# Two-block network: mixers, gated feed-forward layers, eight-expert mixture, 256 tokens

A Trainium2 kernel in Tile, and a series of changes to it. Each change is traced through the code, then its result is given.

The kernel keeps 256 tokens as two 128-row tiles and runs feed-forward, attention, convolution, state-space and gated-linear-attention layers, followed by a mixture of eight experts. Weights arrive by DMA as 2048-column `raw` tiles. Unless `split` is false, `weights` splits each into a high and a low F32R part, and `mm3` sums three matmuls per product in PSUM. Activations come from rotating tags, with twelve `f4` slots of 1024 columns and ten `f2` slots of 512. PSUM is divided into two `acc`, three `mm` and one `tr` tile. Tile draws the semaphores from the tiles' reads and writes, and the generators in `later` are advanced by `pump` between feed-forward blocks.

## The inputs

The reference program's inputs, by name, type and shape:

~~~text
x: float32 [1, 256, 1024]
ffn1_w_gate: float32 [2, 1024, 2816]
ffn1_w_up: float32 [2, 1024, 2816]
ffn1_w_down: float32 [2, 2816, 1024]
ffn2_w_gate: float32 [2, 1024, 2816]
ffn2_w_up: float32 [2, 1024, 2816]
ffn2_w_down: float32 [2, 2816, 1024]
norm_pre: float32 [2, 3, 1024]
norm_post: float32 [2, 3, 1024]
ab_w_in: float32 [1, 1024, 2560]
ab_w_out: float32 [1, 1024, 1024]
lru_conv_w: float32 [1, 4, 512]
lru_conv_b: float32 [1, 512]
lru_gate_a_w: float32 [1, 8, 64, 64]
lru_gate_a_b: float32 [1, 8, 64]
lru_gate_x_w: float32 [1, 8, 64, 64]
lru_gate_x_b: float32 [1, 8, 64]
lru_lambda: float32 [1, 512]
c_w_in: float32 [1, 1024, 3072]
c_conv_w: float32 [1, 3, 1024]
c_w_out: float32 [1, 1024, 1024]
c_2: float32 [1, 1024]
mod_w_2: float32 [2, 1024, 6144]
mod_b_2: float32 [2, 6144]
w_in_2: float32 [2, 1024, 2064]
w_out_2: float32 [2, 1024, 1024]
s5_lam_re_2: float32 [2, 32, 64]
s5_lam_im_2: float32 [2, 32, 64]
s5_log_dt_2: float32 [2, 32]
s5_b_re_2: float32 [2, 32, 64, 16]
s5_b_im_2: float32 [2, 32, 64, 16]
s5_c_re_2: float32 [2, 32, 16, 64]
s5_c_im_2: float32 [2, 32, 16, 64]
s5_d_2: float32 [2, 512]
s5_w_glu_2: float32 [2, 512, 512]
s5_b_glu_2: float32 [2, 512]
gla_w_alpha_up_2: float32 [2, 16, 256]
gla_b_alpha_2: float32 [2, 256]
gla_head_gain_2: float32 [2, 512]
ln_mix_g_2: float32 [2, 1024]
ln_mix_b_2: float32 [2, 1024]
ffn_w_gate_2: float32 [1, 1024, 3584]
ffn_w_up_2: float32 [1, 1024, 3584]
ffn_w_down_2: float32 [1, 3584, 1024]
moe_w_router_2: float32 [1, 1024, 8]
moe_b_router_2: float32 [1, 8]
moe_w_gate_2: float32 [1, 8, 1024, 3584]
moe_w_up_2: float32 [1, 8, 1024, 3584]
moe_w_down_2: float32 [1, 8, 3584, 1024]
ln_ffn_g_2: float32 [2, 1024]
ln_ffn_b_2: float32 [2, 1024]
~~~

## The kernel

This version passes the check below. Parts that the changes do not touch are left out, as marked.

~~~python
import math
from contextlib import ExitStack
import concourse.bass as bass
import concourse.tile as tile
from concourse import mybir
from concourse._compat import with_exitstack
from concourse.masks import make_identity
F32 = mybir.dt.float32
F32R = mybir.dt.float32r
I32 = mybir.dt.int32
BF16 = mybir.dt.bfloat16
AF = mybir.ActivationFunctionType
OP = mybir.AluOpType
AX = mybir.AxisListType
D = 1024
S = 256
KT = 8
DFF = 2816
DFF2 = 3584
RMS_EPS = 1e-6
LN_EPS = 1e-5
def blocks_of(n, w=512):
    return [(i, min(w, n - i)) for i in range(0, n, w)]
class Kern:
    def __init__(self, ctx, tc, I):
        self.tc, self.nc, self.I, self.ctx = tc, tc.nc, I, ctx
        p = lambda name, **kw: ctx.enter_context(tc.tile_pool(name=name, **kw))
# ... lines 28 to 39 left out
        self.ident = self.const.tile([128, 128], F32, name="ident")
        make_identity(nc, self.ident)
    def pump(self, n):
        while n and self.later:
            try:
                next(self.later[0])
                n -= 1
            except StopIteration:
                self.later.pop(0)
    def finish(self, gen):
        while gen in self.later:
            self.pump(1)
    def acc(self):
        return self.ps.tile([128, 1024], F32, name="acc", tag="acc", bufs=2)
    def mm(self):
        return self.ps.tile([128, 512], F32, name="mm", tag="mm", bufs=3)
    def tr(self):
        return self.ps.tile([128, 512], F32, name="tr", tag="tr", bufs=1)
    def f4(self, name, dt=F32, shape=(128, 4, S)):
        return self.act.tile(list(shape), dt, name=name, tag="f4", bufs=12)
    def f2(self, name, shape=(128, 512), dt=F32):
        return self.act.tile(list(shape), dt, name=name, tag="f2", bufs=10)
    def weights(self, src, split=True, cols=2048):
        nc = self.nc
        raw = self.wp.tile([128, 2048], F32, name="raw", tag="raw", bufs=4)[:, :cols]
        nc.sync.dma_start(raw, src)
        if not split:
            return raw
        hi = self.wp.tile([128, 2048], F32R, name="whi", tag="whi", bufs=3)[:, :cols]
        lo = self.wp.tile([128, 2048], F32R, name="wlo", tag="wlo", bufs=3)[:, :cols]
        nc.scalar.activation(hi, raw, AF.Copy)
        nc.vector.tensor_tensor(lo, raw, hi, op=OP.subtract)
        return hi, lo
    def mm3(self, out, a, b, start, stop, **kw):
        mm = self.nc.tensor.matmul
        mm(out, lhsT=a[0], rhs=b[0], start=start, stop=False, **kw)
        mm(out, lhsT=a[0], rhs=b[1], start=False, stop=False, **kw)
        mm(out, lhsT=a[1], rhs=b[0], start=False, stop=stop, **kw)
    def rsqrt(self, v, n=1):
        nc = self.nc
        y = self.small.tile([128, 8, n], F32, name="rsq", tag="rsq%d" % n)
        it = self.small.tile([128, n], I32, name="rsi", tag="rsi%d" % n)
# ... lines 82 to 94 left out
    def rms_scale(self, src):
        nc = self.nc
        junk = self.act.tile([128, 1024], BF16, name="junk", tag="junk", bufs=1)
        ss = self.small.tile([128, 1], F32, name="ss", tag="ss")
        v = self.small.tile([128, 1], F32, name="ssv", tag="ssv")
        nc.scalar.activation(junk, src, AF.Square, accum_out=ss)
        nc.vector.tensor_scalar(v, ss, 1.0 / 1024, RMS_EPS, op0=OP.mult, op1=OP.add)
        return self.rsqrt(v)
    def row(self, src):
        g = self.act.tile([128, 1024], F32, name="grow", tag="grow", bufs=3)
        self.nc.sync.dma_start(g, bass.AP(tensor=src.tensor, offset=src.offset, ap=[[0, 128], [1, 1024]]))
        return g
    def xt_tiles(self):
        return [[self.f4(n + str(h), F32R) for n in ("xth", "xtl")] for h in range(2)]
    def transposed(self, src, t, xt, gcols, bcols=None):
        nc = self.nc
        for half in range(2):
            p = self.tr()
            for i in range(4):
                k = 4 * half + i
                nc.tensor.transpose(p[:, 128 * i:128 * i + 128], src[:, 128 * k:128 * k + 128], self.ident)
            xg = self.f2("xg", (128, 4, 128))
            nc.vector.tensor_tensor(xg, p.rearrange("p (k s) -> p k s", k=4),
                                    gcols[:, 4 * half:4 * half + 4].unsqueeze(2).to_broadcast([128, 4, 128]),
                                    op=OP.mult)
            if bcols is not None:
                nc.vector.tensor_tensor(xg, xg, bcols[:, 4 * half:4 * half + 4].unsqueeze(2).to_broadcast([128, 4, 128]),
                                        op=OP.add)
            hi = xt[half][0][:, :, 128 * t:128 * t + 128]
            lo = xt[half][1][:, :, 128 * t:128 * t + 128]
            nc.scalar.activation(hi, xg, AF.Copy)
            nc.vector.tensor_tensor(lo, xg, hi, op=OP.subtract)
    def rows_times(self, xt, width, chunks, out):
        per = 2048 // width
        ps = [self.mm() for _ in range(2)]
        for c, ch in enumerate(chunks):
            hi, lo = self.weights(ch)
            for t in range(2):
                for i in range(per):
                    k = c * per + i
                    cols = slice(i * width, (i + 1) * width)
                    self.mm3(ps[t][:, :width], [x[:, k % 4, 128 * t:128 * t + 128] for x in xt[k // 4]],
                             (hi[:, cols], lo[:, cols]), k == 0, k == KT - 1)
        for t in range(2):
            out(t, ps[t][:, :width])
    def ffn(self, xt, scales, gate, up, down, dff, steps):
        nc = self.nc
        accs = [self.acc() for _ in range(2)]
        blks = blocks_of(dff)
        def hidden(j):
            f0, fw = blks[j]
            n, ci = KT * fw // 2048, KT * f0 // 2048
            sg, hs = {}, {}
            def do_gate(t, p):
                sg[t] = self.f2("sg")[:, :fw]
                nc.scalar.activation(sg[t], p, AF.Silu, scale=scales[t] if scales else 1.0)
            def do_up(t, p):
                hs[t] = self.f2("hs")[:, :fw]
                nc.vector.scalar_tensor_tensor(hs[t], p, scales[t] if scales else 1.0, sg[t],
                                               op0=OP.mult, op1=OP.mult)
            self.rows_times(xt, fw, [gate[ci + i] for i in range(n)], do_gate)
            self.rows_times(xt, fw, [up[ci + i] for i in range(n)], do_up)
            return hs
        def outer(j, hs):
            f0, fw = blks[j]
            n, ci = KT * fw // 2048, KT * f0 // 2048
            nk = fw // 128
            ht = [self.f4(m, F32R) for m in ("hth", "htl")]
            for t in range(2):
                p = self.tr()
                for i in range(nk):
                    nc.tensor.transpose(p[:, 128 * i:128 * i + 128], hs[t][:, 128 * i:128 * i + 128], self.ident)
                pv = p[:, :fw].rearrange("p (k s) -> p k s", k=nk)
                self.split_to([a[:, :nk, 128 * t:128 * t + 128] for a in ht], pv)
            for c in range(n):
                hi, lo = self.weights(down[ci + c])
                for t in range(2):
                    for i in range(2):
                        k = 2 * c + i
                        for h in range(2):
                            cols = slice(1024 * i + 512 * h, 1024 * i + 512 * h + 512)
                            self.mm3(accs[t][:, 512 * h:512 * h + 512],
                                     [x[:, k, 128 * t:128 * t + 128] for x in ht],
                                     (hi[:, cols], lo[:, cols]),
                                     f0 == 0 and k == 0, j == len(blks) - 1 and k == nk - 1)
        hs = hidden(0)
        for j in range(len(blks)):
            nxt = hidden(j + 1) if j + 1 < len(blks) else None
            outer(j, hs)
            self.pump(steps)
            hs = nxt
        return accs
    def out_proj(self, lhs, chunks):
        accs = [self.acc() for _ in range(2)]
        nk = len(lhs)
        for c in range(nk // 2):
            hi, lo = self.weights(chunks[c])
            for t in range(2):
                for i in range(2):
                    k = 2 * c + i
                    for h in range(2):
                        cols = slice(1024 * i + 512 * h, 1024 * i + 512 * h + 512)
                        self.mm3(accs[t][:, 512 * h:512 * h + 512],
                                 [x[:, 128 * t:128 * t + 128] for x in lhs[k]],
                                 (hi[:, cols], lo[:, cols]), k == 0, k == nk - 1)
        return accs
    def post_norm(self, accs, grow, factor):
        nc = self.nc
        for t in range(2):
            r = self.rms_scale(accs[t])
            if factor != 1.0:
                r2 = self.small.tile([128, 1], F32, name="r2", tag="r2")
                nc.vector.tensor_scalar(r2, r, factor, None, op0=OP.mult)
                r = r2
            tmp = self.f4("tmp", shape=(128, 1024))
            nc.vector.scalar_tensor_tensor(tmp, accs[t], r, grow, op0=OP.mult, op1=OP.mult)
            nc.vector.tensor_tensor(self.x[t], self.x[t], tmp, op=OP.add)
    def cols_of(self, xt, chunks, out):
        ps = [self.mm() for _ in range(2)]
        for c, ch in enumerate(chunks):
# ... lines 215 to 222 left out
        for b in range(4):
            out(b, ps[b // 2][:, 256 * (b % 2):256 * (b % 2) + 256])
    def split_to(self, dst, src):
        self.nc.scalar.activation(dst[0], src, AF.Copy)
        self.nc.vector.tensor_tensor(dst[1], src, dst[0], op=OP.subtract)
    def exp_small(self, pool, x, n):
        nc = self.nc
        t = pool.tile([128, 8, n], F32, name="exs", tag="exs%d" % n, bufs=1)
        ki = pool.tile([128, n], I32, name="exi", tag="exi%d" % n, bufs=1)
# ... lines 232 to 245 left out
    def mixer_attn_lru(self, xt, C):
# ... lines 247 to 249 left out
        for j in range(3):
            def put(t, p, j=j):
                nc.scalar.activation(qk[t][:, 512 * j:512 * j + 512] if j < 2 else va[t], p, AF.Copy)
            self.rows_times(xt, 512, [I["abi"][2 * j], I["abi"][2 * j + 1]], put)
# ... lines 254 to 274 left out
        def put_x(b, p):
            nc.scalar.activation(lx[:, b], p, AF.Copy)
        def put_g(b, p):
            nc.scalar.activation(gl[:, b, :], p, AF.Copy)
# ... lines 279 to 281 left out
        for hq in range(2):
            pt0 = [self.f2("pt0", (128, 2, S)) for _ in range(2)]
            pt1 = [self.f2("pt1", (128, 2, 128)) for _ in range(2)]
            for t in range(2):
                w = 128 * (t + 1)
                for s in range(2):
# ... lines 288 to 297 left out
                    mx = self.small.tile([128, 2], F32, name="mx")
                    nc.vector.tensor_reduce(mx, sc, axis=AX.X, op=OP.max, negate=True)
                    sm = self.small.tile([128, 2], F32, name="sm")
                    for i in range(2):
                        nc.scalar.activation(sc[:, i], sc[:, i], AF.Exp, bias=mx[:, i:i + 1], accum_out=sm[:, i:i + 1])
                    rs = self.small.tile([128, 2], F32, name="rs")
# ... lines 304 to 339 left out
        sp = self.small.tile([128, 8, 4], F32, name="sp", bufs=1)
# ... lines 341 to 380 left out
    def log1p_small(self, pool, out, e, n):
        nc = self.nc
        t = pool.tile([128, 4, n], F32, name="l1p", tag="l1p%d" % n, bufs=1)
        nc.vector.tensor_scalar(t[:, 0], e, 2.0, None, op0=OP.add)
        nc.vector.reciprocal(t[:, 0], t[:, 0])
        nc.vector.tensor_tensor(t[:, 0], t[:, 0], e, op=OP.mult)
        nc.vector.tensor_tensor(t[:, 1], t[:, 0], t[:, 0], op=OP.mult)
        nc.vector.tensor_scalar(t[:, 2], t[:, 1], 1.0 / 17, 1.0 / 15, op0=OP.mult, op1=OP.add)
        for m in (13, 11, 9, 7, 5, 3, 1):
            nc.vector.tensor_tensor(t[:, 2], t[:, 2], t[:, 1], op=OP.mult)
            nc.vector.tensor_scalar(t[:, 2], t[:, 2], 1.0 / m, None, op0=OP.add)
        nc.vector.scalar_tensor_tensor(out, t[:, 2], 2.0, t[:, 0], op0=OP.mult, op1=OP.mult)
# ... lines 393 to 399 left out
            def put_c(b, p):
                nc.scalar.activation(gc[:, b], p, AF.Copy)
            def put_x(b, p):
                k = 4 * half + b
                nc.vector.tensor_tensor(z[:, b], gc[:, b], p, op=OP.mult)
                nc.vector.tensor_scalar(cv[:, b], z[:, b], taps[:, 3 * k + 2:3 * k + 3], None, op0=OP.mult)
                for i in (1, 0):
                    nc.vector.scalar_tensor_tensor(cv[:, b, 2 - i:], z[:, b, 0:S - 2 + i], taps[:, 3 * k + i:3 * k + i + 1],
                                                   cv[:, b, 2 - i:], op0=OP.mult, op1=OP.add)
            def put_b(b, p):
                k = 4 * half + b
                nc.vector.tensor_tensor(yy[:, b], cv[:, b], p, op=OP.mult)
                self.split_to([a[:, b] for a in y[half]], yy[:, b])
# ... lines 413 to 415 left out
    def first_block(self, stages=None):
        nc, I, tc = self.nc, self.I, self.tc
        C = self.C
        C["rope"] = self.const.tile([128, 2, 32], F32, name="rope")
        nc.scalar.dma_start(C["rope"], I["rope"])
        C["pre"] = self.const.tile([128, 2, 3, 8], F32, name="pre")
        nc.scalar.dma_start(C["pre"], I["pre"])
        C["lru"] = self.const.tile([128, 32], F32, name="lru")
        nc.scalar.dma_start(C["lru"], I["lru"])
        C["cconv"] = self.const.tile([128, 24], F32, name="cconv")
        nc.scalar.dma_start(C["cconv"], I["cconv"])
        C["hbias"] = self.const.tile([128, 8], F32, name="hbias")
        nc.vector.tensor_scalar(C["hbias"], C["lru"][:, 20:28], 0.5, None, op0=OP.mult)
        C["causal"] = self.const.tile([128, 256], F32, name="causal")
# ... lines 430 to 432 left out
        self.x = [self.res.tile([128, D], F32, name="x%d" % t) for t in range(2)]
        for t in range(2):
            nc.scalar.dma_start(self.x[t], I["x"][128 * t:128 * t + 128, :])
        for l in range(2):
            for part in range(3):
# ... lines 438 to 440 left out
                if part != 1:
# ... lines 442 to 446 left out
                    accs = self.ffn(xt, scales, I["f%dg" % n][l], I["f%du" % n][l], I["f%dd" % n][l], DFF, self.steps)
                    self.post_norm(accs, grow, 0.5)
                else:
                    xt = self.xt_tiles()
                    for t in range(2):
                        r = self.rms_scale(self.x[t])
                        xn = self.f4("xn", shape=(128, 1024))
                        nc.vector.tensor_scalar(xn, self.x[t], r, None, op0=OP.mult)
                        self.transposed(xn, t, xt, C["pre"][:, l, part])
                    accs = (self.mixer_attn_lru if l == 0 else self.mixer_conv)(xt, C)
                    self.post_norm(accs, grow, 1.0)
    def modulation(self, l):
        nc, I, C = self.nc, self.I, self.C
        cols = self.modc[l]
        for v in range(6):
            acc = self.prep.tile([128, 1024], F32, name="macc", tag="p4", bufs=4)
            for c in range(4):
                raw = self.weights(I["modw"][l, v, c], split=False)
                for i in range(2):
                    k = 2 * c + i
                    w = raw[:, 1024 * i:1024 * i + 1024]
                    if k == 0:
                        nc.vector.tensor_scalar(acc, w, C["cact"][:, 0:1], None, op0=OP.mult)
                    else:
                        nc.vector.scalar_tensor_tensor(acc, w, C["cact"][:, k:k + 1], acc, op0=OP.mult, op1=OP.add)
                yield
            if v in (2, 5):
                brow = self.prep.tile([128, 1024], F32, name="brow", tag="p4", bufs=4)[0:1]
                nc.sync.dma_start(brow, I["mod_b"][l, v:v + 1])
                for h in range(2):
                    p = self.mm()[0:1]
                    s_ = slice(512 * h, 512 * h + 512)
                    nc.tensor.matmul(p, lhsT=C["ones"][:, 0:1], rhs=acc[:, s_], start=True, stop=True)
                    nc.vector.scalar_tensor_tensor(brow[:, s_], p, 1.0, brow[:, s_], op0=OP.add, op1=OP.add)
                nc.sync.dma_start(self.gates[l][v // 3:v // 3 + 1], brow)
            else:
                p = self.mm()
                for k in range(8):
                    nc.tensor.matmul(p[:, k:k + 1], lhsT=acc[:, 128 * k:128 * k + 128], rhs=C["ones"][:, 0:1],
                                     start=True, stop=True)
                nc.vector.scalar_tensor_tensor(cols[:, v], p[:, 0:8], 1.0 if v in (1, 4) else 0.0, C["modb"][:, l, v],
                                               op0=OP.add, op1=OP.add)
            yield
    def layer_norm(self, accs, gate, grow, brow):
        nc = self.nc
        ns = []
        for t in range(2):
# ... lines 494 to 496 left out
            st = self.small.tile([128, 2, 6], F32, name="bst")
            for h in range(2):
                nc.vector.bn_stats(st[:, h], z[:, 512 * h:512 * h + 512])
            mv = self.small.tile([128, 2], F32, name="bmv")
            nc.vector.bn_aggr(mv, st)
            v = self.small.tile([128, 1], F32, name="ssv", tag="ssv")
# ... lines 503 to 509 left out
    def reduce_angle(self, dst, src, k):
        nc = self.nc
        nc.vector.tensor_scalar(k, src, 1.0 / (2 * math.pi), None, op0=OP.mult)
        nc.vector.tensor_scalar(k, k, 12582912.0, None, op0=OP.add)
        nc.vector.tensor_scalar(k, k, 12582912.0, None, op0=OP.subtract)
        nc.vector.scalar_tensor_tensor(dst, k, -6.28125, src, op0=OP.mult, op1=OP.add)
        nc.vector.scalar_tensor_tensor(dst, k, -1.9350051879882812e-3, dst, op0=OP.mult, op1=OP.add)
        nc.vector.scalar_tensor_tensor(dst, k, -3.0199159819567e-7, dst, op0=OP.mult, op1=OP.add)
        nc.vector.tensor_scalar(dst, dst, 3.1415925, -3.1415925, op0=OP.min, op1=OP.max)
    def sin_cos(self, sn, cs, ang):
        nc = self.nc
        nc.scalar.activation(sn, ang, AF.Sin)
        nc.scalar.activation(cs, ang, AF.Abs)
        nc.scalar.activation(cs, cs, AF.Sin, bias=self.halfpi, scale=-1.0)
    def s5_prepare(self, l):
        nc, I, C = self.nc, self.I, self.C
        sd = self.sd[l]
        pp = self.prep
        p4 = lambda name, shape=(128, 1024): pp.tile(list(shape), F32, name=name, tag="p4", bufs=4)
        pc = pp.tile([128, 3, 16], F32, name="s5p", bufs=1)
        nc.sync.dma_start(pc, I["s5p"][l])
        lre, lim = pc[:, 0], pc[:, 1]
        w = pp.tile([128, 19, 16], F32, name="s5w", bufs=1)
        tt = lambda o, a, b, op: nc.vector.tensor_tensor(o, a, b, op=op)
        ts = lambda o, a, s1, o1, s2=None, o2=None: nc.vector.tensor_scalar(o, a, s1, s2, op0=o1, **({"op1": o2} if o2 else {}))
        dt = self.exp_small(pp, pc[:, 2], 16)
        tt(w[:, 0], lre, dt, OP.mult)
        tt(w[:, 1], lim, dt, OP.mult)
# ... lines 538 to 546 left out
        gp = pp.tile([128, 2, 16, 5], F32, name="s5g", bufs=1)
        fp = pp.tile([128, 2, 16, 4], F32, name="s5f", bufs=1)
# ... lines 549 to 570 left out
        def times_l(a, dst, src):
            tt(w[:, 14], a[:, 0, :, src], gp[:, 0, :, 1], OP.mult)
            tt(w[:, 15], a[:, 1, :, src], gp[:, 1, :, 1], OP.mult)
            tt(a[:, 0, :, dst], w[:, 14], w[:, 15], OP.subtract)
            tt(w[:, 14], a[:, 0, :, src], gp[:, 1, :, 1], OP.mult)
            tt(w[:, 15], a[:, 1, :, src], gp[:, 0, :, 1], OP.mult)
            tt(a[:, 1, :, dst], w[:, 14], w[:, 15], OP.add)
# ... lines 578 to 600 left out
        for blk in range(4):
            f = lambda a, ri, n: a[:, ri, 4 * blk:4 * blk + 4, :].unsqueeze(3).to_broadcast([128, 4, n, 32])
            def given(which, n):
                bc = self.f2("s5bc", (128, 2, 4, 32))
                nc.sync.dma_start(bc, I["s5bc"][l, blk, :, which])
                return lambda ri: bc[:, ri].unsqueeze(2).to_broadcast([128, 4, n, 32])
            m = given(1, 5)
            tmp = p4("s5t")[:, :640].rearrange("p (j t c) -> p j t c", j=4, t=5)
            E = [p4("s5E%d" % i)[:, :640].rearrange("p (j t c) -> p j t c", j=4, t=5) for i in range(2)]
# ... lines 610 to 621 left out
            T = p4("s5T", (128, 2, 4, 4, 32))
# ... lines 623 to 646 left out
            tt(k2, self.ident.unsqueeze(1).to_broadcast([128, 4, 128]), idd, OP.mult)
            pv = p.rearrange("p (j c) -> p j c", j=4)
            for s in range(4):
                rows = slice(32 * s, 32 * s + 32)
                tt(k2[rows, :, 32 * s:], k2[rows, :, 32 * s:], pv[rows, :, 0:128 - 32 * s], OP.add)
            nc.sync.dma_start(sd[8 + blk // 2][:, 512 * (blk % 2):512 * (blk % 2) + 512],
                              k2.rearrange("p a b -> p (a b)"))
            yield
    def s5_load(self, l, i):
        t = self.f4("s5m", shape=(128, 1024))
        self.nc.sync.dma_start(t, self.sd[l][i])
        return t
    def s5_states(self, l, u2):
        nc = self.nc
        accs = [self.acc() for _ in range(2)]
        cs, sn = (self.s5_load(l, i) for i in (11, 12))
        zr = [self.f4("z%d" % i, shape=(128, 1024)) for i in range(2)]
        for h in range(2):
            for blk in (2 * h, 2 * h + 1):
                tb = self.s5_load(l, blk).rearrange("p (j r c) -> p j r c", j=4, r=2)
                for j in range(4):
                    for ri in range(2):
                        c = 64 * (4 * blk + j)
                        nc.tensor.matmul(accs[ri][:, c:c + 64], lhsT=tb[:, j, ri], rhs=u2[:, 4 * blk + j],
                                         start=True, stop=True)
            s = slice(512 * h, 512 * h + 512)
            dec, tm = self.f2("dec"), self.f2("ztmp")
            nc.sync.dma_start(dec, self.sd[l][10][:, s])
            for ri, op in ((0, OP.add), (1, OP.subtract)):
                nc.vector.tensor_tensor(zr[ri][:, s], accs[ri][:, s], cs[:, s], op=OP.mult)
                nc.vector.tensor_tensor(tm, accs[1 - ri][:, s], sn[:, s], op=OP.mult)
                nc.vector.tensor_tensor(zr[ri][:, s], zr[ri][:, s], tm, op=op)
                nc.vector.tensor_tensor_scan(zr[ri][:, s], dec, zr[ri][:, s], 0.0, op0=OP.mult, op1=OP.add)
        st = [self.f4("st%d" % i, shape=(128, 1024)) for i in range(2)]
        for h in range(2):
            s = slice(512 * h, 512 * h + 512)
            tm = self.f2("ztmp")
            for ri, op in ((0, OP.subtract), (1, OP.add)):
                nc.vector.tensor_tensor(st[ri][:, s], cs[:, s], zr[ri][:, s], op=OP.mult)
                nc.vector.tensor_tensor(tm, sn[:, s], zr[1 - ri][:, s], op=OP.mult)
                nc.vector.tensor_tensor(st[ri][:, s], st[ri][:, s], tm, op=op)
        return [a.rearrange("p (g n) -> p g n", n=64) for a in st]
    def s5_outputs(self, l, u2, st):
        nc = self.nc
        yt = self.f4("yt", shape=(128, 1024))
        yd = self.dram.tile([512, 4, 64], F32, name="yd", tag="yd", bufs=2)
        for h in range(2):
            p = self.mm()
            kk = self.s5_load(l, 8 + h).rearrange("p (g c) -> p g c", g=8)
            for b2 in range(2):
                E = self.s5_load(l, 4 + 2 * h + b2).rearrange("p (r j c) -> p r j c", r=2, j=4)
                for j in range(4):
                    g = 8 * h + 4 * b2 + j
                    o = p[:, 64 * (4 * b2 + j):64 * (4 * b2 + j) + 64]
                    nc.tensor.matmul(o, lhsT=kk[:, 4 * b2 + j], rhs=u2[:, g], start=True, stop=False)
                    for ri in range(2):
                        nc.tensor.matmul(o[:, 1:64], lhsT=E[:, ri, j], rhs=st[ri][:, g, 0:63], start=False, stop=ri == 1)
            nc.scalar.activation(yt[:, 512 * h:512 * h + 512], p, AF.Gelu_apprx_tanh)
            for t in range(4):
                nc.sync.dma_start(yd.rearrange("(g c) t n -> c g t n", c=32)[:, 8 * h:8 * h + 8, t],
                                  yt[32 * t:32 * t + 32, 512 * h:512 * h + 512].rearrange("p (g n) -> p g n", n=64))
        yg = self.f4("yg")
        for h in range(2):
            nc.sync.dma_start(yg[:, 2 * h:2 * h + 2], yd.rearrange("(b p) t n -> p b (t n)", p=128)[:, 2 * h:2 * h + 2])
        return yg
# ... lines 712 to 731 left out
    def gla(self, l, qk, zz, va, sg):
# ... lines 733 to 759 left out
        X = self.f2("Sx", (128, 4, 128))
        for s in range(2):
            nc.gpsimd.memset(Sm[s], 0.0)
        def put(level, lhs, rhs):
            for s in range(2):
                p = self.mm()
                for t in range(2):
                    for hp in range(2):
                        o = slice(256 * hp + 128 * t, 256 * hp + 128 * t + 128)
                        c = 256 * t + 128 * hp
                        nc.tensor.matmul(p[:, c:c + 128], lhsT=lhs[64 * s:64 * s + 64, o], rhs=rhs[64 * s:64 * s + 64, o],
                                         start=True, stop=True)
                nc.vector.copy_predicated(Sm[s], C["masks"][:, level].unsqueeze(1).to_broadcast([128, 4, 128]),
                                          p.rearrange("p (a b) -> p a b", a=4))
        put(7, k, q)
        for lev in range(8):
# ... lines 776 to 779 left out
            R = self.f2("R")
# ... lines 781 to 802 left out
        for t in range(2):
# ... lines 804 to 813 left out
            ss = self.small.tile([128, 4], F32, name="gss")
            junk = self.act.tile([128, 1024], BF16, name="junk", tag="junk", bufs=1)
# ... lines 816 to 828 left out
    def mixer_s5_gla(self, l, xt):
# ... lines 830 to 847 left out
        ud = self.dram.tile([512, 4, 64], F32, name="ud", tag="ud", bufs=2)
        def put_u(b, p):
            nc.scalar.activation(us[:, b].rearrange("p s n -> p n s"), p.rearrange("p (n s) -> p n s", s=4), AF.Copy)
            nc.sync.dma_start(ud[128 * b:128 * b + 128], us[:, b])
# ... lines 852 to 856 left out
        def put_qk(b, p):
            nc.scalar.activation(qk[:, b], p, AF.Copy, scale=0.125 if b < 2 else 1.0)
        self.cols_of(xt, [I["win"][l, 2], I["win"][l, 3]], put_qk)
        def values():
            va = [self.f2("va%d" % t) for t in range(2)]
            def put_v(t, p):
                nc.scalar.activation(va[t], p, AF.Copy)
            self.rows_times(xt, 512, [I["win"][l, 4], I["win"][l, 5]], put_v)
            return va
        def out_gates():
            sg = [self.f2("sg%d" % t) for t in range(2)]
            hg = self.f2("hg")
            nc.sync.dma_start(hg, bass.AP(tensor=I["hgain"].tensor, offset=I["hgain"][l].offset, ap=[[0, 128], [1, 512]]))
            def put_g(t, p):
                th = self.f2("gth")
                nc.scalar.activation(th, p, AF.Tanh, scale=0.5)
                nc.vector.scalar_tensor_tensor(sg[t], th, 1.0, p, op0=OP.add, op1=OP.mult)
                nc.vector.scalar_tensor_tensor(sg[t], sg[t], 0.5, hg, op0=OP.mult, op1=OP.mult)
            self.rows_times(xt, 512, [I["win"][l, 6], I["win"][l, 7]], put_g)
            return sg
# ... lines 877 to 882 left out
    def second_setup(self, layers=(0, 1)):
        nc, I, C = self.nc, self.I, self.C
        for name, shape in (("modb", [128, 2, 6, 8]), ("lncol", [128, 4, 2, 8]), ("bglu", [128, 2, 4]),
                            ("balpha", [128, 2, 2]), ("s5d", [128, 2, 16]), ("cvec", [128, 8])):
            C[name] = self.const.tile(shape, F32, name=name)
            nc.scalar.dma_start(C[name], I[name])
        C["masks"] = self.const.tile([128, 8, 128], mybir.dt.uint8, name="masks")
# ... lines 890 to 892 left out
        C["cact"] = self.const.tile([128, 8], F32, name="cact")
        nc.scalar.activation(C["cact"], C["cvec"], AF.Silu)
        C["hglu"] = self.const.tile([128, 2, 4], F32, name="hglu")
        nc.vector.tensor_scalar(C["hglu"], C["bglu"], 0.5, None, op0=OP.mult)
        C["ones"] = self.const.tile([128, 128], F32, name="ones")
        nc.gpsimd.memset(C["ones"], 1.0)
        C["reset"] = self.const.tile([128, 256], F32, name="reset")
        nc.gpsimd.memset(C["reset"], 1.0)
        nc.gpsimd.memset(C["reset"].rearrange("p (a b) -> p a b", b=64)[:, :, 0:1], 0.0)
        C["count"] = self.const.tile([128, 64], F32, name="count")
        nc.gpsimd.iota(C["count"], pattern=[[1, 64]], base=1, channel_multiplier=0, allow_small_or_imprecise_dtypes=True)
        self.halfpi = self.const.tile([128, 1], F32, name="halfpi")
        nc.vector.memset(self.halfpi, math.pi / 2)
        self.modc = [self.res.tile([128, 6, 8], F32, name="modc%d" % l) for l in range(2)]
        self.sd = [self.dram.tile([13, 128, 1024], F32, name="s5d%d" % l) for l in range(2)]
        self.gates = [self.dram.tile([2, 1024], F32, name="gates%d" % l) for l in range(2)]
# ... lines 909 to 912 left out
    def second_block(self, layers=(0, 1), stop=None):
# ... lines 914 to 916 left out
        for l in layers:
# ... lines 918 to 920 left out
            for part in range(2):
                sc, shf = mc[:, 3 * part + 1], mc[:, 3 * part]
                if lncol is not None:
                    ab = self.small.tile([128, 2, 8], F32, name="ab")
# ... lines 925 to 945 left out
    def experts(self, base, ns, sc, shf, posm, comb, fsum):
        nc, I, C = self.nc, self.I, self.C
        nb = DFF2 // 512
        state = {}
        def begin(e):
            oh, oht = [], []
            for t in range(2):
                pe = posm[t][:, e:e + 1]
                if base:
                    pb = self.small.tile([128, 1], F32, name="pb")
                    nc.vector.tensor_scalar(pb, pe, float(-base), None, op0=OP.add)
                    pe = pb
                o = self.act.tile([128, 128], F32R, name="oh", tag="oh", bufs=8)
                nc.vector.tensor_scalar(o, C["slots"], pe, None, op0=OP.is_equal)
                oh.append(o)
                p = self.tr()
                nc.tensor.transpose(p[:, 0:128], pe.to_broadcast([128, 128]), self.ident)
                o = self.act.tile([128, 128], F32R, name="oht", tag="oh", bufs=8)
                nc.vector.tensor_scalar(o, p[:, 0:128], C["slot"], None, op0=OP.is_equal)
                oht.append(o)
            xg = [self.f4(n, F32R, (128, 8, 128)) for n in ("xgh", "xgl")]
            for half in range(2):
                p = self.tr()
                for i in range(4):
                    k = 4 * half + i
                    o = p[:, 128 * i:128 * i + 128]
                    for t in range(2):
                        for w in range(2):
                            nc.tensor.matmul(o, lhsT=ns[t][w][:, 128 * k:128 * k + 128], rhs=oh[t],
                                             start=t == 0 and w == 0, stop=t == 1 and w == 1)
                full = self.f2("xgf", (128, 4, 128))
                for i in range(4):
                    k = 4 * half + i
                    nc.scalar.activation(full[:, i], p[:, 128 * i:128 * i + 128], AF.Identity,
                                         bias=shf[:, k:k + 1], scale=sc[:, k:k + 1])
                self.split_to([a[:, 4 * half:4 * half + 4] for a in xg], full)
            state[e] = oht, xg
        def hidden(e, j):
            xg = state[e][1]
            sg, h = self.f2("esg"), self.f2("eh")
            for which in range(2):
                p = self.mm()
                for c in range(2):
                    hi, lo = self.weights(I["mg" if which == 0 else "mu"][e, 2 * j + c])
                    for i in range(4):
                        k = 4 * c + i
                        cols = slice(512 * i, 512 * i + 512)
                        self.mm3(p, [x[:, k] for x in xg], (hi[:, cols], lo[:, cols]), k == 0, k == 7)
                if which == 0:
                    nc.scalar.activation(sg, p, AF.Silu)
                else:
                    nc.vector.tensor_tensor(h, p, sg, op=OP.mult)
            return h
        def outer(e, j, h):
            if j == 0:
                state[e] += (self.acc(),)
            acc = state[e][2]
            p = self.tr()
            for i in range(4):
                nc.tensor.transpose(p[:, 128 * i:128 * i + 128], h[:, 128 * i:128 * i + 128], self.ident)
            ht = [self.f2(n, (128, 4, 128), F32R) for n in ("eth", "etl")]
            self.split_to(ht, p.rearrange("p (a b) -> p a b", a=4))
            for c in range(2):
                hi, lo = self.weights(I["md"][e, 2 * j + c])
                for i in range(2):
                    k = 2 * c + i
                    for half in range(2):
                        cols = slice(1024 * i + 512 * half, 1024 * i + 512 * half + 512)
                        self.mm3(acc[:, 512 * half:512 * half + 512], [x[:, k] for x in ht],
                                 (hi[:, cols], lo[:, cols]), j == 0 and k == 0, j == nb - 1 and k == 3)
        def end(e):
            oht, _, acc = state.pop(e)
            ys = [self.f4(n, F32R, (128, 1024)) for n in ("ysh", "ysl")]
            self.split_to(ys, acc)
            for t in range(2):
                for half in range(2):
                    s = slice(512 * half, 512 * half + 512)
                    p = self.mm()
                    for w in range(2):
                        nc.tensor.matmul(p, lhsT=oht[t], rhs=ys[w][:, s], start=w == 0, stop=w == 1)
                    if e == 0 and base == 0:
                        nc.vector.tensor_scalar(fsum[t][:, s], p, comb[t][:, e:e + 1], None, op0=OP.mult)
                    else:
                        nc.vector.scalar_tensor_tensor(fsum[t][:, s], p, comb[t][:, e:e + 1], fsum[t][:, s],
                                                       op0=OP.mult, op1=OP.add)
        todo = [(e, j) for e in range(8) for j in range(nb)]
        begin(0)
        h = hidden(0, 0)
        for n, (e, j) in enumerate(todo):
            if j == 2 and e < 7:
                begin(e + 1)
            nxt = hidden(*todo[n + 1]) if n + 1 < len(todo) else None
            outer(e, j, h)
            if j == nb - 1:
                end(e)
            h = nxt
    def moe(self, src, sc, shf):
        nc, I, tc, C = self.nc, self.I, self.tc, self.C
        tt = lambda o, a, b, op: nc.vector.tensor_tensor(o, a, b, op=op)
        wr = self.const.tile([128, 8, 8], F32, name="wr")
        nc.scalar.dma_start(wr, I["wr"])
        br = self.const.tile([128, 8], F32, name="br")
        nc.scalar.dma_start(br, bass.AP(tensor=I["br"].tensor, offset=I["br"].offset, ap=[[0, 128], [1, 8]]))
        upper = self.const.tile([128, 128], F32, name="upper")
# ... lines 1050 to 1052 left out
        before = self.const.tile([128, 8, 8], F32, name="before")
# ... lines 1054 to 1056 left out
        C["slots"] = self.const.tile([128, 128], F32, name="slots")
        nc.gpsimd.iota(C["slots"], pattern=[[1, 128]], base=0, channel_multiplier=0, allow_small_or_imprecise_dtypes=True)
        C["slot"] = self.const.tile([128, 1], F32, name="slot")
        nc.gpsimd.iota(C["slot"], pattern=[[0, 1]], base=0, channel_multiplier=1, allow_small_or_imprecise_dtypes=True)
        keep = lambda name, n=8: [self.const.tile([128, n], F32, name=name + str(t)) for t in range(2)]
        sel, comb, posm = keep("sel"), keep("comb"), keep("posm")
        ns = []
        for t in range(2):
            lp = self.mm()
            for half in range(2):
                p = self.tr()
                for i in range(4):
                    k = 4 * half + i
                    nc.tensor.transpose(p[:, 128 * i:128 * i + 128], src[t][:, 128 * k:128 * k + 128], self.ident)
                xf = self.f2("xf", (128, 4, 128))
                for i in range(4):
                    k = 4 * half + i
                    nc.scalar.activation(xf[:, i], p[:, 128 * i:128 * i + 128], AF.Identity,
                                         bias=shf[:, k:k + 1], scale=sc[:, k:k + 1])
                for i in range(4):
                    k = 4 * half + i
                    nc.tensor.matmul(lp[:, 0:8], lhsT=xf[:, i], rhs=wr[:, k], start=k == 0, stop=k == 7)
            lg = self.small.tile([128, 8], F32, name="lg")
# ... lines 1080 to 1082 left out
            cmp = self.small.tile([128, 2, 8, 8], F32, name="cmp", bufs=1)
# ... lines 1084 to 1087 left out
            rk = self.small.tile([128, 8], F32, name="rk")
            nc.vector.tensor_reduce(rk, cmp[:, 0], axis=AX.X, op=OP.add)
            nc.vector.tensor_scalar(sel[t], rk, 2.0, None, op0=OP.is_lt)
            mx = self.small.tile([128, 1], F32, name="lmx")
            nc.vector.tensor_reduce(mx, lg, axis=AX.X, op=OP.max, negate=True)
            ex = self.small.tile([128, 8], F32, name="lex")
            nc.scalar.activation(ex, lg, AF.Exp, bias=mx)
            tt(ex, ex, sel[t], OP.mult)
            sm = self.small.tile([128, 1], F32, name="lsm")
            nc.vector.tensor_reduce(sm, ex, axis=AX.X, op=OP.add)
            nc.vector.reciprocal(sm, sm)
            nc.vector.tensor_scalar(comb[t], ex, sm, None, op0=OP.mult)
            n = [self.f4(m, F32R, (128, 1024)) for m in ("nh", "nl")]
            self.split_to(n, src[t])
            ns.append(n)
        for t in range(2):
            p = self.mm()
            if t:
                nc.tensor.matmul(p[:, 0:8], lhsT=C["ones"], rhs=sel[0], start=True, stop=False)
            nc.tensor.matmul(p[:, 0:8], lhsT=upper, rhs=sel[t], start=t == 0, stop=True)
            nc.vector.scalar_tensor_tensor(posm[t], p[:, 0:8], 1.0, sel[t], op0=OP.add, op1=OP.mult)
            nc.vector.tensor_scalar(posm[t], posm[t], -1.0, None, op0=OP.add)
        p = self.mm()
        for t in range(2):
            nc.tensor.matmul(p[:, 0:8], lhsT=C["ones"], rhs=sel[t], start=t == 0, stop=t == 1)
        cnt = self.const.tile([128, 1], F32, name="cnt")
        nc.vector.tensor_reduce(cnt, p[:, 0:8], axis=AX.X, op=OP.max)
        cnti = self.const.tile([128, 1], I32, name="cnti")
        nc.vector.tensor_copy(cnti, cnt)
        fsum = [self.f4("fsum", shape=(128, 1024)) for _ in range(2)]
        self.experts(0, ns, sc, shf, posm, comb, fsum)
        most = nc.values_load(cnti[0:1, 0:1], min_val=0, max_val=S)
        with tc.If(most > 128):
            self.experts(128, ns, sc, shf, posm, comb, fsum)
        return fsum
    def store(self, out):
        for t in range(2):
            self.nc.sync.dma_start(out[128 * t:128 * t + 128, :], self.x[t])
def prep(inputs):
    import numpy as np
    A = {}
    c = np.ascontiguousarray
    def kblocks(w):
        k, n = w.shape
        out = []
        for f0, fw in blocks_of(n):
            b = w[:, f0:f0 + fw].reshape(k // 128, 128, fw)
            per = 2048 // fw
            out.append(b.reshape(k // 128 // per, per, 128, fw).transpose(0, 2, 1, 3).reshape(-1, 128, 2048))
        return c(np.concatenate(out, 0))
    def rblocks(w):
        return c(w.reshape(-1, 2, 128, 1024).transpose(0, 2, 1, 3).reshape(-1, 128, 2048))
# ... lines 1140 to 1218 left out
def body(ctx, tc, I, out):
    k = Kern(ctx, tc, I)
    k.second_setup()
    k.first_block()
    k.second_block()
    k.store(out)
def kernel(**inputs):
# ... lines 1226 to 1230 left out
    I = {n: nc.dram_tensor("in_" + n, a.shape, mybir.dt.from_np(a.dtype), kind="ExternalInput").ap()
         for n, a in arrays.items()}
    out = nc.dram_tensor("out_0_dram", (S, D), F32, kind="ExternalOutput").ap()
# ... lines 1234 to 1238 left out
~~~

## The check

Each version is built for the chip and then run in the instruction-level simulator with its race detector on. The run must end, and the outputs must be finite and agree with the reference within bounds. A version can fail by a data race (a PSUM bank conflict among them), a semaphore race, a deadlock, NaN or inf, wrong values, a read of memory that it has not written, or a refusal by the build. The simulator fills memory that was never written with NaN and refuses most reads of bytes that still belong to an earlier tile. Tile gives a tile its slot at its first write; tiles of one tag take their slots in the order in which the code first writes them, while other ready work may be reordered; a deadlock over slots is found when the kernel is built.

## Change 1, to the kernel above

~~~diff
--- before.py
+++ after.py
@@ -124,7 +124,7 @@
             lo = xt[half][1][:, :, 128 * t:128 * t + 128]
             nc.scalar.activation(hi, xg, AF.Copy)
             nc.vector.tensor_tensor(lo, xg, hi, op=OP.subtract)
-    def rows_times(self, xt, width, chunks, out):
+    def rows_times(self, xt, width, chunks, out, mid=None):
         per = 2048 // width
         ps = [self.mm() for _ in range(2)]
         for c, ch in enumerate(chunks):
@@ -955,7 +955,7 @@
                     pb = self.small.tile([128, 1], F32, name="pb")
                     nc.vector.tensor_scalar(pb, pe, float(-base), None, op0=OP.add)
                     pe = pb
-                o = self.act.tile([128, 128], F32R, name="oh", tag="oh", bufs=8)
+                o = self.act.tile([128, 128], F32, name="oh", tag="oh", bufs=8)
                 nc.vector.tensor_scalar(o, C["slots"], pe, None, op0=OP.is_equal)
                 oh.append(o)
                 p = self.tr()
@@ -970,9 +970,7 @@
                     k = 4 * half + i
                     o = p[:, 128 * i:128 * i + 128]
                     for t in range(2):
-                        for w in range(2):
-                            nc.tensor.matmul(o, lhsT=ns[t][w][:, 128 * k:128 * k + 128], rhs=oh[t],
-                                             start=t == 0 and w == 0, stop=t == 1 and w == 1)
+                        nc.tensor.matmul(o, lhsT=ns[t][:, 128 * k:128 * k + 128], rhs=oh[t], start=t == 0, stop=t == 1)
                 full = self.f2("xgf", (128, 4, 128))
                 for i in range(4):
                     k = 4 * half + i
@@ -980,31 +978,34 @@
                                          bias=shf[:, k:k + 1], scale=sc[:, k:k + 1])
                 self.split_to([a[:, 4 * half:4 * half + 4] for a in xg], full)
             state[e] = oht, xg
-        def hidden(e, j):
-            xg = state[e][1]
-            sg, h = self.f2("esg"), self.f2("eh")
-            for which in range(2):
-                p = self.mm()
-                for c in range(2):
-                    hi, lo = self.weights(I["mg" if which == 0 else "mu"][e, 2 * j + c])
-                    for i in range(4):
-                        k = 4 * c + i
-                        cols = slice(512 * i, 512 * i + 512)
-                        self.mm3(p, [x[:, k] for x in xg], (hi[:, cols], lo[:, cols]), k == 0, k == 7)
-                if which == 0:
-                    nc.scalar.activation(sg, p, AF.Silu)
-                else:
-                    nc.vector.tensor_tensor(h, p, sg, op=OP.mult)
+        def product(e, j, w):
+            p = self.mm()
+            for c in range(2):
+                hi, lo = self.weights(I[w][e, 2 * j + c])
+                for i in range(4):
+                    k = 4 * c + i
+                    cols = slice(512 * i, 512 * i + 512)
+                    self.mm3(p, [x[:, k] for x in state[e][1]], (hi[:, cols], lo[:, cols]), k == 0, k == 7)
+            return p
+        def do_gate(e, j):
+            sg = self.f2("esg")
+            nc.scalar.activation(sg, product(e, j, "mg"), AF.Silu)
+            return sg
+        def do_up(e, j, sg):
+            h = self.f2("eh")
+            nc.vector.tensor_tensor(h, product(e, j, "mu"), sg, op=OP.mult)
             return h
-        def outer(e, j, h):
-            if j == 0:
-                state[e] += (self.acc(),)
-            acc = state[e][2]
+        def turn(h):
             p = self.tr()
             for i in range(4):
                 nc.tensor.transpose(p[:, 128 * i:128 * i + 128], h[:, 128 * i:128 * i + 128], self.ident)
             ht = [self.f2(n, (128, 4, 128), F32R) for n in ("eth", "etl")]
             self.split_to(ht, p.rearrange("p (a b) -> p a b", a=4))
+            return ht
+        def do_down(e, j, ht):
+            if j == 0:
+                state[e] += (self.acc(),)
+            acc = state[e][2]
             for c in range(2):
                 hi, lo = self.weights(I["md"][e, 2 * j + c])
                 for i in range(2):
@@ -1030,15 +1031,19 @@
                                                        op0=OP.mult, op1=OP.add)
         todo = [(e, j) for e in range(8) for j in range(nb)]
         begin(0)
-        h = hidden(0, 0)
+        h = do_up(0, 0, do_gate(0, 0))
         for n, (e, j) in enumerate(todo):
             if j == 2 and e < 7:
                 begin(e + 1)
-            nxt = hidden(*todo[n + 1]) if n + 1 < len(todo) else None
-            outer(e, j, h)
+            if n + 1 < len(todo):
+                sg = do_gate(*todo[n + 1])
+                ht = turn(h)
+                h = do_up(*todo[n + 1], sg)
+            else:
+                ht = turn(h)
+            do_down(e, j, ht)
             if j == nb - 1:
                 end(e)
-            h = nxt
     def moe(self, src, sc, shf):
         nc, I, tc, C = self.nc, self.I, self.tc, self.C
         tt = lambda o, a, b, op: nc.vector.tensor_tensor(o, a, b, op=op)
@@ -1060,7 +1065,6 @@
         nc.gpsimd.iota(C["slot"], pattern=[[0, 1]], base=0, channel_multiplier=1, allow_small_or_imprecise_dtypes=True)
         keep = lambda name, n=8: [self.const.tile([128, n], F32, name=name + str(t)) for t in range(2)]
         sel, comb, posm = keep("sel"), keep("comb"), keep("posm")
-        ns = []
         for t in range(2):
             lp = self.mm()
             for half in range(2):
@@ -1097,9 +1101,6 @@
             nc.vector.tensor_reduce(sm, ex, axis=AX.X, op=OP.add)
             nc.vector.reciprocal(sm, sm)
             nc.vector.tensor_scalar(comb[t], ex, sm, None, op0=OP.mult)
-            n = [self.f4(m, F32R, (128, 1024)) for m in ("nh", "nl")]
-            self.split_to(n, src[t])
-            ns.append(n)
         for t in range(2):
             p = self.mm()
             if t:
@@ -1115,10 +1116,10 @@
         cnti = self.const.tile([128, 1], I32, name="cnti")
         nc.vector.tensor_copy(cnti, cnt)
         fsum = [self.f4("fsum", shape=(128, 1024)) for _ in range(2)]
-        self.experts(0, ns, sc, shf, posm, comb, fsum)
+        self.experts(0, src, sc, shf, posm, comb, fsum)
         most = nc.values_load(cnti[0:1, 0:1], min_val=0, max_val=S)
         with tc.If(most > 128):
-            self.experts(128, ns, sc, shf, posm, comb, fsum)
+            self.experts(128, src, sc, shf, posm, comb, fsum)
         return fsum
     def store(self, out):
         for t in range(2):
~~~

The change gathers expert tokens by multiplying `src` with an F32 `oh` instead of the split F32R pair, and divides `hidden` and `outer` into `product`, `do_gate`, `do_up`, `turn` and `do_down`, issuing `turn` between gate and up. Two things are to be checked: whether `src` holds its values through the last gather of both `experts` calls, and whether `esg`, `eh`, `eth` and `etl` obtain `f2` slots in the new order.

`src` is two tiles of 1024 columns, and `moe` already transposes them with the F32 `self.ident`. `oh` is now F32 too, so both gather operands have one type. From the place where `split_to(n, src[t])` stood to `return fsum`, every line is printed. `experts` names the tiles only as `lhsT`, and its results go to `fsum`. A tile is released after all its accessors, including those under `tc.If(most > 128)`. In `f4` the four `nh`/`nl` tiles are gone. Two `fsum`, four `xgh`/`xgl` for two experts, two `ysh`/`ysl` and at most two for `src` make ten of twelve. Both `src` tiles keep their values and slots for the second call.

The first writes per step run `esg` of step n+1, `eth` and `etl` of n, `eh` of n+1. The up multiply frees `esg`, `turn`'s transposes free the old `eh`, and `do_down` frees `eth` and `etl`. Counting the old `eh`, five are live, and `begin` adds two `xgf`, so seven of ten. Every release comes from earlier code. `begin(e + 1)` at `j == 2` fills `state` before `product` reads it at `j == 6`.

Verdict: it passes the check.

Result: the version passed the check.

## Change 2, on top of change 1

~~~diff
--- before.py
+++ after.py
@@ -135,37 +135,42 @@
                     cols = slice(i * width, (i + 1) * width)
                     self.mm3(ps[t][:, :width], [x[:, k % 4, 128 * t:128 * t + 128] for x in xt[k // 4]],
                              (hi[:, cols], lo[:, cols]), k == 0, k == KT - 1)
+            if mid is not None and c == 0:
+                mid()
         for t in range(2):
             out(t, ps[t][:, :width])
     def ffn(self, xt, scales, gate, up, down, dff, steps):
         nc = self.nc
         accs = [self.acc() for _ in range(2)]
         blks = blocks_of(dff)
-        def hidden(j):
-            f0, fw = blks[j]
-            n, ci = KT * fw // 2048, KT * f0 // 2048
-            sg, hs = {}, {}
-            def do_gate(t, p):
-                sg[t] = self.f2("sg")[:, :fw]
+        span = lambda j: (KT * blks[j][0] // 2048, KT * blks[j][1] // 2048)
+        def do_gate(j, mid=None):
+            ci, n = span(j)
+            sg = {}
+            def put(t, p):
+                sg[t] = self.f2("sg")[:, :blks[j][1]]
                 nc.scalar.activation(sg[t], p, AF.Silu, scale=scales[t] if scales else 1.0)
-            def do_up(t, p):
-                hs[t] = self.f2("hs")[:, :fw]
+            self.rows_times(xt, blks[j][1], [gate[ci + i] for i in range(n)], put, mid)
+            return sg
+        def do_up(j, sg, mid=None):
+            ci, n = span(j)
+            hs = {}
+            def put(t, p):
+                hs[t] = self.f2("hs")[:, :blks[j][1]]
                 nc.vector.scalar_tensor_tensor(hs[t], p, scales[t] if scales else 1.0, sg[t],
                                                op0=OP.mult, op1=OP.mult)
-            self.rows_times(xt, fw, [gate[ci + i] for i in range(n)], do_gate)
-            self.rows_times(xt, fw, [up[ci + i] for i in range(n)], do_up)
+            self.rows_times(xt, blks[j][1], [up[ci + i] for i in range(n)], put, mid)
             return hs
-        def outer(j, hs):
-            f0, fw = blks[j]
-            n, ci = KT * fw // 2048, KT * f0 // 2048
-            nk = fw // 128
-            ht = [self.f4(m, F32R) for m in ("hth", "htl")]
-            for t in range(2):
-                p = self.tr()
-                for i in range(nk):
-                    nc.tensor.transpose(p[:, 128 * i:128 * i + 128], hs[t][:, 128 * i:128 * i + 128], self.ident)
-                pv = p[:, :fw].rearrange("p (k s) -> p k s", k=nk)
-                self.split_to([a[:, :nk, 128 * t:128 * t + 128] for a in ht], pv)
+        def turn(j, t, hs, ht):
+            nk = blks[j][1] // 128
+            p = self.tr()
+            for i in range(nk):
+                nc.tensor.transpose(p[:, 128 * i:128 * i + 128], hs[t][:, 128 * i:128 * i + 128], self.ident)
+            pv = p[:, :128 * nk].rearrange("p (k s) -> p k s", k=nk)
+            self.split_to([a[:, :nk, 128 * t:128 * t + 128] for a in ht], pv)
+        def do_down(j, ht):
+            ci, n = span(j)
+            nk = blks[j][1] // 128
             for c in range(n):
                 hi, lo = self.weights(down[ci + c])
                 for t in range(2):
@@ -176,11 +181,18 @@
                             self.mm3(accs[t][:, 512 * h:512 * h + 512],
                                      [x[:, k, 128 * t:128 * t + 128] for x in ht],
                                      (hi[:, cols], lo[:, cols]),
-                                     f0 == 0 and k == 0, j == len(blks) - 1 and k == nk - 1)
-        hs = hidden(0)
+                                     j == 0 and k == 0, j == len(blks) - 1 and k == nk - 1)
+        hs, nxt = do_up(0, do_gate(0)), None
         for j in range(len(blks)):
-            nxt = hidden(j + 1) if j + 1 < len(blks) else None
-            outer(j, hs)
+            ht = [self.f4(m, F32R) for m in ("hth", "htl")]
+            if j + 1 < len(blks):
+                sg = do_gate(j + 1)
+                turn(j, 0, hs, ht)
+                nxt = do_up(j + 1, sg, lambda: turn(j, 1, hs, ht))
+            else:
+                for t in range(2):
+                    turn(j, t, hs, ht)
+            do_down(j, ht)
             self.pump(steps)
             hs = nxt
         return accs
~~~

The change divides `ffn`'s `hidden` and `outer` into `do_gate`, `do_up`, `turn` and `do_down`, issuing `turn` for `t=0` between gate and up and for `t=1` through `mid` after the first up chunk. Two things are to be checked: whether both column halves of `hth` and `htl` are written before `do_down` reads them, and whether the `tr`, `mm` and `f2` slots suffice in this order.

`blocks_of(2816)` gives five blocks of 512 columns and one of 256, so `span` yields two chunks for each of the first five and one for the last. For `j` from 0 to 4, `turn(j, 0, hs, ht)` writes columns 0 to 127 of both tiles. The lambda writes columns 128 to 255 when `rows_times` reaches `c == 0`, which every chunk list has. It runs inside `do_up`, before `hs = nxt` rebinds anything. At `j == 5` the `else` loop makes both turns. `turn` and `do_down` use the same `nk`, so all that is read has a writer traced earlier.

Each `turn` takes the single `tr` slot and `split_to` empties it, ahead of the next request. Across `mid` two `mm` tiles hold sums, open ones where the up block has two chunks. Each is 512 F32 columns, one whole 2 KiB bank, and the Trainium skill's PSUM page limits the clearing of written-bits by a matmul, which a transpose is, to its own bank. The gate's `mm` tiles are read by `put` before up begins, so three slots serve. Two old `hs`, two `sg` and two new `hs` make six of ten `f2` slots, as many as before the change.

Verdict: it passes the check.

Result: the version passed the check.

## Change 3, on top of change 2

~~~diff
--- before.py
+++ after.py
@@ -135,8 +135,6 @@
                     cols = slice(i * width, (i + 1) * width)
                     self.mm3(ps[t][:, :width], [x[:, k % 4, 128 * t:128 * t + 128] for x in xt[k // 4]],
                              (hi[:, cols], lo[:, cols]), k == 0, k == KT - 1)
-            if mid is not None and c == 0:
-                mid()
         for t in range(2):
             out(t, ps[t][:, :width])
     def ffn(self, xt, scales, gate, up, down, dff, steps):
~~~

The change removes from `rows_times` the two lines that call `mid` after the first chunk, leaving the parameter and the lambda passed to `do_up` in place. Two things are to be checked: whether the `f2` tiles `sg` and `hs` still come free in the order their slots are requested, and whether columns 128 to 255 of `hth` and `htl` are written for every `j` before `do_down` reads them.

`put` in `do_gate` writes two `sg` tiles, and `put` in `do_up` reads them while writing two `hs`. `turn(j, 0, hs, ht)` reads `hs[0]`. For `j` below 5, `hs[1]` is read only by `turn(j, 1, hs, ht)` inside the lambda. With that lambda never called, `hs[1]` has its write as its only access and is released after it. Two old `hs`, two `sg` and two new `hs` are at most six of ten `f2` slots, each freed by earlier code, so that place holds.

`rows_times` now accepts `mid` and ignores it. Thus `turn(j, 0, hs, ht)` fills columns 0 to 127 of `hth` and `htl`, and columns 128 to 255 get a writer only in the `else` loop at `j == 5`. In `do_down(0, ht)` the pass `t=0` reads written columns. The pass `t=1` begins with `mm3`'s first matmul, whose `lhsT=a[0]` is `hth` at `k=0`, columns 128 to 255. Tile has no write to order this read behind. The read is refused there, before the same columns of `htl` are used in the third matmul. On a chip, whatever those columns hold would enter `accs[1]`.

Verdict: it reads memory that it has not written, or goes out of bounds.

Result: the version read memory that it had not written, or went out of bounds.

~~~text
RuntimeError: Attempt to read data for sbuf tensor hth_345 (id: 66) accessed memory that's uninitialized
~~~
